# PEER key scores of the second token block moved to another PSUM bank, and the end-of-layer sum-of-squares reworked (scratch target, partial-sum columns)

A Trainium2 kernel in raw Bass, reviewed for correctness before it was run.

## The reference

~~~python
import jax
import jax.numpy as jnp
from jax import lax
import numpy as np
D_MODEL = 2048
BATCH = 1
SEQ = 256
DEPTH = 2
D_MIX = D_MODEL
ATTN_HEAD_DIM = 64
ATTN_Q_HEADS = (D_MIX // 2) // ATTN_HEAD_DIM
ATTN_KV_HEADS = ATTN_Q_HEADS // 8
ATTN_Q_WIDTH = ATTN_Q_HEADS * ATTN_HEAD_DIM
ATTN_KV_WIDTH = ATTN_KV_HEADS * ATTN_HEAD_DIM
WINDOW = 128
ATTN_BLOCK = WINDOW
ROPE_THETA = 10000.0
HGRN_HEAD_DIM = 128
HGRN_HEADS = (D_MIX // 4) // HGRN_HEAD_DIM
HGRN_WIDTH = HGRN_HEADS * HGRN_HEAD_DIM
MLSTM_HEAD_DIM = 128
MLSTM_HEADS = (D_MIX // 4) // MLSTM_HEAD_DIM
MLSTM_WIDTH = MLSTM_HEADS * MLSTM_HEAD_DIM
MLSTM_CONV = 4
CHUNK = 64
IN_SIZES = (ATTN_Q_WIDTH, ATTN_KV_WIDTH, ATTN_KV_WIDTH,
            HGRN_WIDTH, HGRN_WIDTH, HGRN_WIDTH, HGRN_WIDTH,
            2 * MLSTM_WIDTH, MLSTM_WIDTH, MLSTM_WIDTH, MLSTM_HEADS, MLSTM_HEADS)
IN_DIM = sum(IN_SIZES)
MIX_OUT = ATTN_Q_WIDTH + HGRN_WIDTH + MLSTM_WIDTH
PEER_HEADS = 8
PEER_NKEYS = 128
PEER_EXPERTS = PEER_NKEYS * PEER_NKEYS
PEER_TOPK = 16
PEER_KEY_DIM = 256
PEER_TOKEN_BLOCK = 128
NORM_EPS = 1e-6
NEG_BIG = -1e30
TINY = 1e-30
kernel_name = "hymba_hgrn2_mlstm_swa_peer_trunk"
def rms_norm(x, g):
    xf = x.astype(jnp.float32)
    y = xf * lax.rsqrt(jnp.mean(xf * xf, axis=-1, keepdims=True) + NORM_EPS)
    return (y * g.astype(jnp.float32)).astype(x.dtype)
def split_cols(t, sizes):
    return jnp.split(t, np.cumsum(sizes)[:-1].tolist(), axis=-1)
def rotary(x, pos):
    half = x.shape[-1] // 2
    inv = ROPE_THETA ** (-jnp.arange(half, dtype=jnp.float32) / half)
    ang = pos.astype(jnp.float32)[:, None] * inv[None, :]
    cos = jnp.cos(ang)[None, :, None, :]
    sin = jnp.sin(ang)[None, :, None, :]
    xf = x.astype(jnp.float32)
    x1, x2 = xf[..., :half], xf[..., half:]
    return jnp.concatenate([x1 * cos - x2 * sin, x2 * cos + x1 * sin], axis=-1).astype(x.dtype)
def causal_depthwise_conv(x, w):
    k_width, s = w.shape[0], x.shape[1]
    xp = jnp.pad(x, ((0, 0), (k_width - 1, 0), (0, 0)))
    return sum(xp[:, j:j + s] * w[j] for j in range(k_width))
def to_chunks(t, c):
    b, s, h = t.shape[:3]
    t = t.reshape((b, s // c, c, h) + t.shape[3:])
    return jnp.moveaxis(t, (1, 3), (0, 2))
def from_chunks(t):
    t = jnp.moveaxis(t, (0, 2), (1, 3))
    b, n, c, h, d = t.shape
    return t.reshape(b, n * c, h, d)
def sliding_window_attention(q, k, v, sinks):
    b, s, hq, dh = q.shape
    hkv = k.shape[2]
    g = hq // hkv
    w = ATTN_BLOCK
    n = s // w
    qb = q.reshape(b, n, w, hkv, g, dh)
    def band(t):
        tb = t.reshape(b, n, w, hkv, dh)
        prev = jnp.pad(tb, ((0, 0), (1, 0), (0, 0), (0, 0), (0, 0)))[:, :-1]
        return jnp.concatenate([prev, tb], axis=2)
    kb, vb = band(k), band(v)
    logits = jnp.einsum('bnqhgd,bnkhd->bnhgqk', qb, kb).astype(jnp.float32) * (dh ** -0.5)
    qi = jnp.arange(w)[:, None]
    kj = jnp.arange(2 * w)[None, :]
    rel = qi + w - kj
    blk = jnp.arange(n)[:, None, None]
    valid = (rel >= 0) & (rel < WINDOW) & (blk * w - w + kj >= 0)
    logits = jnp.where(valid[None, :, None, None], logits, NEG_BIG)
    sink = jnp.broadcast_to(sinks.astype(jnp.float32).reshape(1, 1, hkv, g, 1, 1),
                            logits.shape[:-1] + (1,))
    probs = jax.nn.softmax(jnp.concatenate([logits, sink], axis=-1), axis=-1)[..., :-1]
    out = jnp.einsum('bnhgqk,bnkhd->bnqhgd', probs.astype(v.dtype), vb)
    return out.reshape(b, s, hq * dh)
def hgrn2_chunkwise(q, k, v, log_f):
    b, s, h, dk = q.shape
    dv = v.shape[-1]
    qc, kc, vc, ac = (to_chunks(t.astype(jnp.float32), CHUNK) for t in (q, k, v, log_f))
    causal = jnp.tril(jnp.ones((CHUNK, CHUNK), dtype=bool))[:, :, None]
    def step(state, inp):
        qi, ki, vi, ai = inp
        cum = jnp.cumsum(ai, axis=2)
        o_inter = jnp.einsum('bhtk,bhkv->bhtv', qi * jnp.exp(cum), state)
        rel = jnp.where(causal, cum[:, :, :, None, :] - cum[:, :, None, :, :], NEG_BIG)
        scores = jnp.einsum('bhtk,bhsk,bhtsk->bhts', qi, ki, jnp.exp(rel))
        o_intra = jnp.einsum('bhts,bhsv->bhtv', scores, vi)
        last = cum[:, :, -1]
        k_dec = ki * jnp.exp(last[:, :, None, :] - cum)
        state = jnp.exp(last)[..., None] * state + jnp.einsum('bhsk,bhsv->bhkv', k_dec, vi)
        return state, o_inter + o_intra
    init = jnp.zeros((b, h, dk, dv), jnp.float32)
    _, out = lax.scan(step, init, (qc, kc, vc, ac))
    return from_chunks(out)
def mlstm_chunkwise(q, k, v, i_pre, log_f):
    b, s, h, dk = q.shape
    dv = v.shape[-1]
    qc, kc, vc, ic, fc = (to_chunks(t.astype(jnp.float32), CHUNK) for t in (q, k, v, i_pre, log_f))
    causal = jnp.tril(jnp.ones((CHUNK, CHUNK), dtype=bool))
    def step(carry, inp):
        c_st, n_st, m = carry
        qi, ki, vi, ii, fi = inp
        cum = jnp.cumsum(fi, axis=-1)
        log_d = jnp.where(causal, cum[..., :, None] - cum[..., None, :] + ii[..., None, :], NEG_BIG)
        log_inter = cum + m[..., None]
        m_t = jnp.maximum(jnp.max(log_d, axis=-1), log_inter)
        w_intra = jnp.exp(log_d - m_t[..., None])
        w_inter = jnp.exp(log_inter - m_t)
        qk = jnp.einsum('bhtd,bhsd->bhts', qi, ki) * w_intra
        num = jnp.einsum('bhts,bhsv->bhtv', qk, vi) \
            + w_inter[..., None] * jnp.einsum('bhtd,bhdv->bhtv', qi, c_st)
        den = jnp.sum(qk, axis=-1) + w_inter * jnp.einsum('bhtd,bhd->bht', qi, n_st)
        h_out = num / jnp.maximum(jnp.abs(den), jnp.exp(-m_t))[..., None]
        last = cum[..., -1]
        log_w = last[..., None] - cum + ii
        m_new = jnp.maximum(last + m, jnp.max(log_w, axis=-1))
        w_s = jnp.exp(log_w - m_new[..., None])
        decay = jnp.exp(last + m - m_new)
        c_new = decay[..., None, None] * c_st + jnp.einsum('bhs,bhsd,bhsv->bhdv', w_s, ki, vi)
        n_new = decay[..., None] * n_st + jnp.einsum('bhs,bhsd->bhd', w_s, ki)
        return (c_new, n_new, m_new), h_out
    init = (jnp.zeros((b, h, dk, dv), jnp.float32), jnp.zeros((b, h, dk), jnp.float32),
            jnp.zeros((b, h), jnp.float32))
    _, out = lax.scan(step, init, (qc, kc, vc, ic, fc))
    return from_chunks(out)
def hybrid_mixer(h, w_in, w_out, sinks, lower_bound, hgrn_gain, conv_w, i_bias, f_bias):
    b, s, _ = h.shape
    pos = jnp.arange(s)
    (qa, ka, va, qh, fh, ih, gh, qkm, vm, om, im, fm) = split_cols(h @ w_in, IN_SIZES)
    qa = rotary(qa.reshape(b, s, ATTN_Q_HEADS, ATTN_HEAD_DIM), pos)
    ka = rotary(ka.reshape(b, s, ATTN_KV_HEADS, ATTN_HEAD_DIM), pos)
    va = va.reshape(b, s, ATTN_KV_HEADS, ATTN_HEAD_DIM)
    y_attn = sliding_window_attention(qa, ka, va, sinks)
    hs = (b, s, HGRN_HEADS, HGRN_HEAD_DIM)
    fz = fh.astype(jnp.float32)
    lb = lower_bound.astype(jnp.float32)
    f_gate = lb + (1.0 - lb) * jax.nn.sigmoid(fz)
    log_f = jnp.log(jnp.maximum(f_gate, TINY))
    k_h = (1.0 - lb) * jax.nn.sigmoid(-fz)
    o_h = hgrn2_chunkwise(jax.nn.silu(qh).reshape(hs), k_h.reshape(hs), ih.reshape(hs), log_f.reshape(hs))
    y_hgrn = rms_norm(o_h.astype(h.dtype), hgrn_gain.reshape(HGRN_HEADS, HGRN_HEAD_DIM))
    y_hgrn = y_hgrn.reshape(b, s, HGRN_WIDTH) * jax.nn.silu(gh)
    qk = jax.nn.silu(causal_depthwise_conv(qkm, conv_w))
    qm, km = jnp.split(qk, 2, axis=-1)
    ms = (b, s, MLSTM_HEADS, MLSTM_HEAD_DIM)
    o_m = mlstm_chunkwise(qm.reshape(ms), (km * MLSTM_HEAD_DIM ** -0.5).reshape(ms), vm.reshape(ms),
                          im + i_bias, jax.nn.log_sigmoid((fm + f_bias).astype(jnp.float32)))
    y_mlstm = jax.nn.sigmoid(om) * o_m.reshape(b, s, MLSTM_WIDTH).astype(h.dtype)
    y = jnp.concatenate([y_attn, y_hgrn, y_mlstm], axis=-1)
    return y @ w_out
def peer_ffn(x, w_query, sub_keys, expert_u, expert_v):
    b, s, d = x.shape
    xt = x.reshape(-1, d)
    t = xt.shape[0]
    q = (xt @ w_query).reshape(t, PEER_HEADS, 2, PEER_KEY_DIM // 2)
    s1 = jnp.einsum('thd,hnd->thn', q[:, :, 0], sub_keys[0]).astype(jnp.float32)
    s2 = jnp.einsum('thd,hnd->thn', q[:, :, 1], sub_keys[1]).astype(jnp.float32)
    v1, i1 = lax.top_k(s1, PEER_TOPK)
    v2, i2 = lax.top_k(s2, PEER_TOPK)
    cand = (v1[..., :, None] + v2[..., None, :]).reshape(t, PEER_HEADS, PEER_TOPK * PEER_TOPK)
    cidx = (i1[..., :, None] * PEER_NKEYS + i2[..., None, :]).reshape(t, PEER_HEADS, PEER_TOPK * PEER_TOPK)
    top_s, sel = lax.top_k(cand, PEER_TOPK)
    idx = jnp.take_along_axis(cidx, sel, axis=-1)
    gate = jax.nn.softmax(top_s, axis=-1)
    def block(args):
        xb, ib, gb = args
        pre = jnp.einsum('td,thkd->thk', xb, expert_u[ib])
        act = jax.nn.gelu(pre.astype(jnp.float32), approximate=False) * gb
        return jnp.einsum('thk,thkd->td', act.astype(xb.dtype), expert_v[ib])
    nb = t // PEER_TOKEN_BLOCK
    out = lax.map(block, (xt.reshape(nb, PEER_TOKEN_BLOCK, d),
                          idx.reshape(nb, PEER_TOKEN_BLOCK, PEER_HEADS, PEER_TOPK),
                          gate.reshape(nb, PEER_TOKEN_BLOCK, PEER_HEADS, PEER_TOPK)))
    return out.reshape(b, s, d)
def setup_inputs(seed: int = 0) -> dict:
    key = jax.random.key(seed)
    ks = jax.random.split(key, 17)
    def nrm(k, shape, scale):
        return jax.random.normal(k, shape, jnp.float32) * scale
    return {
        'x': nrm(ks[0], (BATCH, SEQ, D_MODEL), 1.0),
        'norm_mix': 1.0 + nrm(ks[1], (DEPTH, D_MODEL), 0.02),
        'w_in': nrm(ks[2], (DEPTH, D_MODEL, IN_DIM), D_MODEL ** -0.5),
        'w_out': nrm(ks[3], (DEPTH, MIX_OUT, D_MODEL), MIX_OUT ** -0.5),
        'attn_sinks': nrm(ks[4], (DEPTH, ATTN_Q_HEADS), 0.5),
        'hgrn_lb_logits': nrm(ks[5], (DEPTH, HGRN_WIDTH), 0.5),
        'hgrn_out_norm': 1.0 + nrm(ks[6], (DEPTH, HGRN_WIDTH), 0.02),
        'mlstm_conv': nrm(ks[7], (DEPTH, MLSTM_CONV, 2 * MLSTM_WIDTH), MLSTM_CONV ** -0.5),
        'mlstm_i_bias': nrm(ks[8], (DEPTH, MLSTM_HEADS), 0.1),
        'mlstm_f_bias': jnp.linspace(3.0, 6.0, MLSTM_HEADS, dtype=jnp.float32)[None, :]
                        + nrm(ks[9], (DEPTH, MLSTM_HEADS), 0.1),
        'norm_ffn': 1.0 + nrm(ks[10], (DEPTH, D_MODEL), 0.02),
        'peer_query': nrm(ks[11], (DEPTH, D_MODEL, PEER_HEADS * PEER_KEY_DIM), D_MODEL ** -0.5),
        'peer_sub_keys': nrm(ks[12], (DEPTH, 2, PEER_HEADS, PEER_NKEYS, PEER_KEY_DIM // 2),
                             (PEER_KEY_DIM // 2) ** -0.5),
        'peer_u': nrm(ks[13], (DEPTH, PEER_EXPERTS, D_MODEL), D_MODEL ** -0.5),
        'peer_v': nrm(ks[14], (DEPTH, PEER_EXPERTS, D_MODEL), PEER_TOPK ** -0.5),
        'norm_final': 1.0 + nrm(ks[15], (D_MODEL,), 0.02),
    }
def reference(x, norm_mix, w_in, w_out, attn_sinks, hgrn_lb_logits, hgrn_out_norm, mlstm_conv,
              mlstm_i_bias, mlstm_f_bias, norm_ffn, peer_query, peer_sub_keys, peer_u, peer_v,
              norm_final):
    p = jax.nn.softmax(hgrn_lb_logits.astype(jnp.float32), axis=0)
    lower_bounds = jnp.cumsum(p, axis=0) - p[0:1]
    for l in range(DEPTH):
        h = rms_norm(x, norm_mix[l])
        x = x + hybrid_mixer(h, w_in[l], w_out[l], attn_sinks[l], lower_bounds[l], hgrn_out_norm[l],
                             mlstm_conv[l], mlstm_i_bias[l], mlstm_f_bias[l])
        h = rms_norm(x, norm_ffn[l])
        x = x + peer_ffn(h, peer_query[l], peer_sub_keys[l], peer_u[l], peer_v[l])
    return rms_norm(x, norm_final)
_drawn_inputs = setup_inputs
def setup_inputs(seed=0):
    import zlib
    import numpy as np
    out = dict(_drawn_inputs(seed))
    spreads = {}
    factors = {'attn_sinks': 4.618,
     'hgrn_out_norm': 3.004,
     'mlstm_i_bias': 22.761,
     'norm_final': 7.534,
     'norm_ffn': 2.808}
    for name, (base, spread) in spreads.items():
        noise = np.random.default_rng([zlib.crc32(name.encode()), seed]).standard_normal(out[name].shape)
        drawn = base * np.exp(spread * noise) if base else spread * noise
        out[name] = jnp.asarray(drawn.astype(out[name].dtype))
    for name, factor in factors.items():
        out[name] = (out[name] * factor).astype(out[name].dtype)
    return out
~~~

## The kernel before

This version failed with a data race:

~~~text
PsumBankConflict: PSUM bank conflict (core 0): DVE READ(PS) and the earlier Activation READ(PS) both use PSUM bank 5, partitions 0-31, and nothing orders them: the earlier instruction is Activation instruction #194 and engine DVE is only synchronized with Activation instructions through #192. Two engines may not access one 2048-byte PSUM bank within the same 32-partition quadrant at the same time, reads included and whether or not their bytes overlap (here partitions 0-127 on Activation and 0-127 on DVE): the bank is one single-ported RAM per partition and the hardware does not arbitrate. On trn2 the NEFF runs to completion and NRT reports TRAINIUM_NC_ERROR_TYPE_PSUM_COLLISION (NRT_EXEC_COMPLETED_WITH_ERR, code 1004), a colliding read can return corrupted data and a colliding Activation or DVE write is mostly dropped; measured for every pairing of a PE write, an Activation read or write and a DVE read or write in one block, clean across quadrants and across banks. Order the two with a semaphore wait, or put them on different banks. (neuron-cc's scheduler fences such pairs, in a pass concourse does not run; Tile serializes the accesses to each PSUM bank.)
Prior Instruction I-10134 : ACT Activation wait:S[keyed]>=2 out=[dt.float32@work_set+14592:[[16384, 128], [1, 256]]] in=[dt.float32@PS_set+2816:[[4096, 128], [1, 256]], 0, 1, 0] func=ActivationFunctionType.Copy  update:S[scores_kept]++1
[cut]
~~~

Parts that the change does not touch are left out, as marked.

~~~python
from contextlib import ExitStack
import numpy as np
import concourse.bass as bass
from concourse import mybir
ALU = mybir.AluOpType
ACT = mybir.ActivationFunctionType
F32 = mybir.dt.float32
F32R = mybir.dt.float32r
U32 = mybir.dt.uint32
I32 = mybir.dt.int32
AX_X = mybir.AxisListType.X
P = 128
SEQ, D, DEPTH = 256, 2048, 2
NB = SEQ // P
NC = D // P
EPS, NEG, TINY = 1e-6, -1e30, 1e-30
DH, NQ, NKV = 64, 16, 2
NH = 4
CONV = 4
HEADS, NKEYS, TOPK = 8, 128, 16
EXPERTS = NKEYS * NKEYS
FLOOR = 2.0 ** -60
COLS = dict(qa=0, ka=1024, va=1152, qh=1280, fh=1792, ih=2304, gh=2816, qkm=3328, vm=4352, om=4864, gates=5376)
SLABS = [("fh", COLS["fh"], 512), ("qh", COLS["qh"], 512), ("kv", COLS["ka"], 256 + 2 * NH), ("qa0", 0, 512),
         ("qa1", 512, 512), ("qkm0", COLS["qkm"], 512), ("qkm1", COLS["qkm"] + 512, 512),
         ("ih", COLS["ih"], 512), ("vm", COLS["vm"], 512), ("gh", COLS["gh"], 512), ("om", COLS["om"], 512)]
NS = len(SLABS)
KV = [name for name, _, _ in SLABS].index("kv")
NO = D // 512
QC = NC // 4
IN_PIECES, PIECES = 4 * NS, 4 * (NS + NO)
RAWS, HIS, LOS = 2, 3, 2
QP = 4
QPIECES = HEADS // 2 * QP
QTAKES = HEADS // 2
LEVELS = [64, 32, 16, 8, 4, 2, 1]
NL = len(LEVELS)
LEVEL_STEP = [9] + [10 + i for i in range(1, NL + 1)]
BATCHES = [(1, 0, 4), (1, 4, 4), (1, 8, 4), (1, 12, 4), (0, 0, 8), (0, 8, 8)]
NBATCH = len(BATCHES)
GROUPS = HEADS * NB
PICKS = HEADS * TOPK
URING, VRING, TILES = 6, 4, 6
U_ROWS, V_ROWS = GROUPS * TOPK, GROUPS * TOPK
U_SLOT = [len(range(i, U_ROWS, URING)) for i in range(URING)]
TILE_SLOT = [len(range(i, NKEYS, TILES)) for i in range(TILES)]
DENSE = D // 2
TAIL = 4
BATCH = 4
NHOT = P // BATCH
FIRST_LANDED = 6
CONST = {}
# ... lines 53 to 57 left out
NCONST = _at
KEPT = P + NKEYS
# ... lines 60 to 86 left out
def trunk(nc, x, norm_mix, w_in, w_out, attn_sinks, hgrn_lb_logits, hgrn_out_norm, mlstm_conv, mlstm_i_bias,
          mlstm_f_bias, norm_ffn, peer_query, peer_sub_keys, peer_u, peer_v, norm_final, consts, out):
    with ExitStack() as ctx:
        def sb(name, shape, dt=F32):
            return ctx.enter_context(nc.sbuf_tensor(name, shape, dt))
        def signal(name, per_layer, start=0):
            return Signal(ctx.enter_context(nc.semaphore(name)), per_layer, start)
# ... lines 94 to 110 left out
        PS = ctx.enter_context(nc.psum_tensor("PS", [P, 8, 512], F32))
# ... lines 112 to 180 left out
        A = [late[:, 0:NKEYS * P].rearrange("p (i t) -> p i t", i=NKEYS), work[:].rearrange("p (i t) -> p i t", i=NKEYS)]
# ... lines 182 to 343 left out
        def _(sp):
            sp.dma_start(lb_rows, hgrn_lb_logits.rearrange("l (h p) -> (l h) p", p=P)).then_inc(const_loaded.sem, 16)
            sp.dma_start(cst[:, 0:KEPT], consts[:, 0:KEPT]).then_inc(const_loaded.sem, 16)
            sp.dma_start(xs[:, 0, :], x[0, 0:P, :]).then_inc(x_loaded[0].sem, 16)
            for l in range(DEPTH):
                def load_piece(p):
# ... lines 350 to 363 left out
                if l == 0:
                    sp.dma_start(xs[:, 1, :], x[0, P:2 * P, :]).then_inc(x_loaded[1].sem, 16)
                stop_until(sp, "sp", tiles_used.sem, tiles_used.upto(l, 0) if l == 0 else tiles_used.upto(l - 1, 16))
                load_piece(0)
# ... lines 368 to 424 left out
            for b, n, part in ((0, 2, slice(0, D)), (1, 4, slice(0, D // 2)), (1, 6, slice(D // 2, D))):
                sp.wait_ge(normed.sem, normed.upto(DEPTH, n))
                sp.dma_start(out[0, b * P:(b + 1) * P, part], hn[:, b, part]).then_inc(stored.sem, 16)
            sp.wait_ge(stored.sem, 16 * 3)
        @block.tensor
        def _(pe):
# ... lines 431 to 439 left out
            def turn_mix(l, f):
                g, b = mix_tile(f)
                if l > 0 and f == 0:
                    pe.wait_ge(sumsq_ready.sem, sumsq_ready.upto(l - 1, 2))
                if b == 1:
                    pe.wait_ge(turned_dve.sem, turned_dve.upto(l, f - 3))
# ... lines 446 to 470 left out
            for l in range(DEPTH):
# ... lines 472 to 476 left out
                def level(i):
# ... lines 478 to 487 left out
                    else:
# ... lines 489 to 491 left out
                        L = LEVELS[i]
# ... lines 493 to 576 left out
                def m_attend():
                    pe.wait_ge(m_weighted.sem, m_weighted.upto(l, 1))
                    pe.wait_ge(drained.sem, drained.upto(l, 9))
                    for b in range(NB):
                        for h in range(NH):
                            for kb in range(b + 1):
                                w = mp[:, h, b * P:(b + 1) * P] if kb == 0 else mp[:, h, SEQ:SEQ + P]
                                mm = pe.matmul(weighted[:, 2 * b + h // 2, h % 2, :], w, vaug[:, kb, h, :], start=(kb == 0), stop=(kb == b))
                    mm.then_inc(m_out.sem, 1)
# ... lines 586 to 595 left out
                def probs_step(n):
                    def go():
                        turn_probs(n)
                        if n + 1 < NBATCH:
                            scores(n + 1)
                    return go
                steps = {}
                steps[0] = conv_weights
# ... lines 604 to 615 left out
                def turn_mixed(g):
                    pe.wait_ge(mixed.sem, mixed.upto(l, g - 1))
                    for b in range(NB):
                        if g > 2:
                            pe.wait_ge(turned_dve.sem, turned_dve.upto(l, 8 + NB * (g - 1) + b + 1))
                        transposed(2 + b, hn, g, b)
                steps[42] = hgrn_attend
                steps[IN_PIECES] = lambda: turn_mixed(2)
# ... lines 624 to 631 left out
                for p in range(IN_PIECES):
                    if p % 4 == 0 and p >= 8:
                        pe.wait_ge(drained.sem, drained.upto(l, p // 4 - 1))
                    project(l, p)
                    steps.get(p, nothing)()
                def turn_block(g, b):
                    for i in range(4):
                        c = 4 * g + i
                        t = pe.transpose(PS[:, slab_bank(g, b), i * P:(i + 1) * P], hn[:, b, c * P:(c + 1) * P], ident)
                    t.then_inc(turned.sem, 1)
                def turn_slab(g):
# ... lines 643 to 654 left out
                for p in range(IN_PIECES, PIECES):
                    o = p // 4 - NS
                    if p % 4 == 0 and o == 1:
                        pe.wait_ge(drained.sem, drained.upto(l, NS))
                    if p % 4 == 0 and o >= 2:
                        pe.wait_ge(out_taken.sem, out_taken.upto(l, o - 1))
                    if o == 0:
# ... lines 662 to 664 left out
                    if p == IN_PIECES + 5:
                        pe.wait_ge(keys_loaded.sem, keys_loaded.upto(l, 16))
                        for f in range(4):
                            for i in range(4):
                                mm = pe.transpose(PS[:, 4 + f, i * P:(i + 1) * P], keys[:, 4 * f + i, :], ident)
                            mm.then_inc(keys_turned.sem, 1)
                    if p >= PIECES - 4 and p < PIECES - 1:
                        turn_slab(p - (PIECES - 4))
                ht = [m[:].bitcast(F32R) for m in hT]
                q_out = PS[:, 6:8, :].rearrange("p b (m t) -> p (b m) t", m=2)
                first_w = [[m[s][:].rearrange("p (c n) -> p c n", c=NC // 2).bitcast(F32R) for m in (hi, lo)] for s in range(2)]
                def first_block(b, cs, parts):
                    for c in cs:
                        for x, y in parts:
                            mm = pe.matmul(PS[:, 2 + b, 0:256], ht[x][:, c, b * P:(b + 1) * P], first_w[c // (NC // 2)][y][:, c % (NC // 2), :],
                                           start=(c == 0 and (x, y) == (0, 0)), stop=(c == NC - 1 and (x, y) == (1, 0)))
                    return mm
                def turn_first(b):
                    pe.wait_ge(first_natural.sem, first_natural.upto(l, b + 1))
                    for s in range(2):
                        t = pe.transpose(PS[:, 6, s * SEQ + b * P:s * SEQ + (b + 1) * P],
                                         qp_odd[:, (2 * b + s) * P:(2 * b + s + 1) * P], ident)
                    t.then_inc(first_turned.sem, 1)
                def key_first(b):
                    pe.wait_ge(first_taken.sem, first_taken.upto(l, b + 1))
                    pe.wait_ge(top_taken.sem, top_taken.upto(l, b))
                    for s in range(2):
                        mm = pe.matmul(PS[:, 5, (2 * b + s) * P:(2 * b + s + 1) * P], qpT[0][:, s * SEQ + b * P:s * SEQ + (b + 1) * P],
                                       keysT[:, s * HEADS, :], start=True, stop=True)
                    mm.then_inc(first_keyed.sem, 1)
                def query_odd(s):
                    pe.wait_ge(wq_lo_ready.sem, wq_lo_ready.upto(l, 3 + s))
                    for i in range(NC // 2):
                        c = NC // 2 * s + i
                        for m in range(2):
                            mm = products(q_out[:, 2 + m, :], [x[:, i, m * P:(m + 1) * P] for x in first_w[s]], [x[:, c, :] for x in ht],
                                          c == 0 and m == 0, c == NC - 1 and m == 1)
                    mm.then_inc(query_done.sem, 1)
                def query(i, q):
                    pe.wait_ge(wq_lo_ready.sem, wq_lo_ready.upto(l, QP * i + QP + q + 1))
                    w = [m[:].rearrange("p (c n) -> p c n", c=QC).bitcast(F32R) for m in (hi[q % 2], lo[q % 2])]
                    for j in range(QC):
                        c = QC * q + j
                        for m in range(4):
                            mm = products(q_out[:, m, :], [x[:, j, m * P:(m + 1) * P] for x in w], [x[:, c, :] for x in ht],
                                          c == 0 and m % 2 == 0, c == NC - 1 and m % 2 == 1)
                    mm.then_inc(query_done.sem, 1)
                def key_scores(h):
                    pe.wait_ge(query_taken.sem, query_taken.upto(l, h // 2 + 1))
                    pe.wait_ge(top_taken.sem, top_taken.upto(l, h))
                    pe.wait_ge(scores_kept.sem, scores_kept.upto(l, h))
                    for b in range(NB):
                        for s in range(2):
                            mm = pe.matmul(PS[:, 5, (2 * b + s) * P:(2 * b + s + 1) * P],
                                           qpT[h % 2][:, s * SEQ + b * P:s * SEQ + (b + 1) * P],
                                           keysT[:, s * HEADS + h, :], start=True, stop=True)
                    mm.then_inc(keyed.sem, 1)
                def turn_picks(b):
                    pe.wait_ge(act_ready.sem, act_ready.upto(l, b + 1))
                    for w, m in enumerate((pre[:, b, :], i12[:, b, 0, :], i12[:, b, 1, :])):
                        t = pe.transpose(PS[:, 4, w * P:(w + 1) * P], m, ident)
                    t.then_inc(picks_turned.sem, 1)
                def build(b, n):
                    m = b * NHOT + n
                    if b == 0:
                        pe.wait_ge(hot0_ready.sem, hot0_ready.upto(l, n + 1))
                    else:
                        pe.wait_ge(hot1_ready.sem, hot1_ready.upto(l, n + 1))
                    if m >= 2:
                        pe.wait_ge(evicted.sem, evicted.upto(l, m - 1))
                    for u in range(BATCH):
                        mm = pe.matmul(PS[:, 6 + n % 2, u * NKEYS:(u + 1) * NKEYS], hot[:, n % 2, 0, u, :], hot[:, n % 2, 1, u, :],
                                       start=True, stop=True)
                    mm.then_inc(built.sem, 1)
                def dense(i, b):
                    for o in range(2):
                        mm = pe.matmul(PS[:, 2 * b + o, :], A[b][:, i, :], vtile[i % TILES][:, o * 512:(o + 1) * 512],
                                       start=(i == 0), stop=(i == NKEYS - 1))
                    return mm
                def tile_landed(i):
                    pe.wait_ge(tile_loaded[i % TILES].sem, tile_loaded[i % TILES].upto(l, 16 * (i // TILES + 1)))
# ... lines 746 to 795 left out
        def _(act):
            def take_tile(n, f, g, b):
                act.wait_ge(turned.sem, n + 1)
                act.activation(hT[0][:, 4 * g:4 * g + 4, b * P:(b + 1) * P].bitcast(F32R),
                               bank(4 + f % 4).rearrange("p (c t) -> p c t", c=4), ACT.Copy).then_inc(turned_act.sem, 1)
            def take_mix(l, fs):
                for f in fs:
                    take_tile(turned.upto(l, f), f, *mix_tile(f))
            def round_piece(l, p):
# ... lines 805 to 807 left out
                elif p == 0:
                    act.wait_ge(tiles_used.sem, tiles_used.upto(l, 0) if l == 0 else tiles_used.upto(l - 1, 48))
                act.activation(hi[p % HIS][:, 0:width(p)].bitcast(F32R), landing(p)[:, 0:width(p)], ACT.Copy
                               ).then_inc(hi_ready.sem, 1)
            act.wait_ge(logits_ready.sem, 1)
# ... lines 813 to 815 left out
            act.wait_ge(x_loaded[0].sem, 16)
            act.activation(hn[:, 0, :], xs[:, 0, :], ACT.Square, accum_out=ss[:, 0:1]).then_inc(sumsq_ready.sem, 1)
            act.wait_ge(var_ready.sem, 1)
            act.activation(rms[:, 0:1], ss[:, 0:1], ACT.Sqrt).then_inc(std_ready.sem, 1)
            take_mix(0, range(2))
            act.wait_ge(x_loaded[1].sem, 16)
            act.activation(hn[:, 1, :], xs[:, 1, :], ACT.Square, accum_out=ss[:, 1:2]).then_inc(sumsq_ready.sem, 1)
            act.wait_ge(var_ready.sem, 2)
            act.activation(rms[:, 1:2], ss[:, 1:2], ACT.Sqrt).then_inc(std_ready.sem, 1)
            take_mix(0, range(2, 4))
            round_piece(0, 0)
            take_mix(0, range(4, 8))
            for l in range(DEPTH):
# ... lines 829 to 872 left out
                def batch_exps(n):
# ... lines 874 to 884 left out
                    act.wait_ge(probs_turned.sem, probs_turned.upto(l, n + 1))
                    act.activation(probsT, bank(4, 2), ACT.Copy).then_inc(probs_taken.sem, 1)
                drain(0)
                round_to(7)
# ... lines 889 to 907 left out
                act.wait_ge(qk_turned.sem, qk_turned.upto(l, 3))
                act.activation(kT.rearrange("p k t -> p (k t)"), bank(4), ACT.Copy).then_inc(qk_taken_act.sem, 1)
                batch_exps(0)
                drain(5)
# ... lines 912 to 926 left out
                def take_mixed(g):
# ... lines 928 to 930 left out
                    for b in range(NB):
                        if g < 2:
                            act.activation(hT[0][:, 4 * g:4 * g + 4, b * P:(b + 1) * P].bitcast(F32R),
                                           hn[:, b, 512 * g:512 * (g + 1)].rearrange("p (c t) -> p c t", c=4), ACT.Copy
                                           ).then_inc(turned_act.sem, 1)
                        else:
                            take_tile(turned.upto(l, 8 + NB * (g - 2) + b), 2 + b, g, b)
                round_to(45)
                act.wait_ge(hgrn_out.sem, hgrn_out.upto(l, 1))
                act.activation(osq.rearrange("p b h n -> p (b h n)"), bank(4, 2), ACT.Square).then_inc(hgrn_sq.sem, 1)
                take_mixed(0)
                act.wait_ge(hgrn_var.sem, hgrn_var.upto(l, 1))
# ... lines 943 to 951 left out
                for f in range(4):
                    act.wait_ge(keys_turned.sem, keys_turned.upto(l, f + 1))
                    act.activation(keysT[:, 4 * f:4 * f + 4, :].rearrange("p a n -> p (a n)"), bank(4 + f), ACT.Copy
                                   ).then_inc(keys_taken.sem, 1)
                def round_first(j):
# ... lines 957 to 963 left out
                    act.activation(hi[s][:].rearrange("p (c n) -> p c n", c=NC // 2).bitcast(F32R),
                                   first_raw[r][:, s * NC // 2:(s + 1) * NC // 2, :], ACT.Copy).then_inc(wq_hi_ready.sem, 1)
                def round_query(i, q):
                    j = QP * i + QP + q
# ... lines 968 to 973 left out
                    act.wait_ge(query_done.sem, query_done.upto(l, j - 1))
                    act.activation(hi[q % 2][:].bitcast(F32R), query_landing(j), ACT.Copy).then_inc(wq_hi_ready.sem, 1)
                def square_block(o, b):
                    return act.activation(squares[:, b, o * 512:(o + 1) * 512], xs[:, b, o * 512:(o + 1) * 512], ACT.Square,
                                          accum_out=ssq[:, b, o:o + 1])
                def square(o):
                    act.wait_ge(out_taken.sem, out_taken.upto(l, o + 1))
                    for b in range(NB):
                        square_block(o, b)
                def take_block(g, b):
                    act.wait_ge(turned.sem, turned.upto(l, 12 + NB * g + b + 1))
                    act.activation(hT[0][:, 4 * g:4 * g + 4, b * P:(b + 1) * P].bitcast(F32R),
                                   bank(slab_bank(g, b)).rearrange("p (c t) -> p c t", c=4), ACT.Copy).then_inc(turned_act.sem, 1)
                def take_slab(g):
                    act.wait_ge(pieces_used.sem, pieces_used.upto(l, PIECES - 3 + g))
                    for b in range(NB):
                        take_block(g, b)
                def take_natural(b):
                    act.activation(qp_odd[:, b * SEQ:(b + 1) * SEQ], PS[:, 2 + b, 0:SEQ], ACT.Copy).then_inc(first_natural.sem, 1)
                def take_first(b):
                    act.wait_ge(first_turned.sem, first_turned.upto(l, b + 1))
                    q, t = (x.rearrange("p (s t) -> p s t", s=2)[:, :, b * P:(b + 1) * P] for x in (qpT[0], bank(6)))
                    act.activation(q, t, ACT.Copy).then_inc(first_taken.sem, 1)
                act.activation(rms[:], ones[:, 0:NB], ACT.Sqrt)
                for o in range(NO - 1):
# ... lines 999 to 1014 left out
                act.wait_ge(last_taken.sem, last_taken.upto(l, 2))
                square_block(NO - 1, 1).then_inc(sumsq_ready.sem, 1)
                round_first(2)
                act.wait_ge(query_done.sem, query_done.upto(l, 2))
                take_natural(1)
                round_first(3)
                take_first(1)
                act.wait_ge(var_ready.sem, var_ready.upto(l, 1))
                act.activation(rms[:], ss[:], ACT.Sqrt).then_inc(std_ready.sem, 1)
                def take_odd():
                    act.wait_ge(query_done.sem, query_done.upto(l, 4))
                    act.activation(qpT[1], bank(7), ACT.Copy).then_inc(query_taken.sem, 1)
                def take_query(i):
                    act.wait_ge(query_done.sem, query_done.upto(l, QP * i + 2 * QP))
                    act.activation(qpT[0], bank(6), ACT.Copy)
                    act.activation(qpT[1], bank(7), ACT.Copy).then_inc(query_taken.sem, 1)
                def keep_scores(h):
                    if h == 0:
                        act.wait_ge(first_keyed.sem, first_keyed.upto(l, 2))
                        act.wait_ge(wq_lo_ready.sem, wq_lo_ready.upto(l, 4))
                    else:
                        act.wait_ge(keyed.sem, keyed.upto(l, h))
                    act.activation(scores1[:, h, :], PS[:, 5, 2 * P:4 * P], ACT.Copy).then_inc(scores_kept.sem, 1)
                def gate_exp(b):
                    act.wait_ge(tops_ready.sem, tops_ready.upto(l, b + 1))
                    act.activation(tops[:, b, :], tops[:, b, :], ACT.Exp, scale=rstd[:, b:b + 1]).then_inc(gate_exped.sem, 1)
                def gelu(b):
                    act.wait_ge(dotted.sem, dotted.upto(l, b + 1))
                    act.activation(pre[:, b, :], pre[:, b, :], ACT.Gelu, scale=rstd[:, b:b + 1]).then_inc(gelued.sem, 1)
                def take_picks(b):
                    act.wait_ge(picks_turned.sem, picks_turned.upto(l, b + 1))
                    if b == 0:
                        act.activation(turned_picks[:, 0, :], PS[:, 4, 0:P], ACT.Copy)
                        act.activation(turned_picks[:, 1:3, :], PS[:, 4, P:3 * P].rearrange("p (w t) -> p w t", w=2), ACT.Copy, scale=-1.0)
                        act.drain().then_inc(picks_taken.sem, 1)
                    else:
                        act.activation(turned_picks, PS[:, 4, 0:3 * P].rearrange("p (w t) -> p w t", w=3), ACT.Copy
                                       ).then_inc(picks_taken.sem, 1)
                def make_hot(n):
                    if n >= 2:
                        act.wait_ge(built.sem, built.upto(l, n - 1))
                    for w, source in ((0, 2), (1, 1)):
                        for u in range(BATCH):
                            t = BATCH * n + u
                            act.activation(hot[:, n % 2, w, u, :], const("iota"), ACT.Abs, bias=turned_picks[:, source, t:t + 1])
                    act.drain()
                    both = hot[:, n % 2].rearrange("p w u n -> p (w u n)")
                    act.activation(both, both, ACT.Relu, bias=1.0, scale=-1.0)
                    act.drain()
                    for u in range(BATCH):
                        t = BATCH * n + u
                        a = act.activation(hot[:, n % 2, 1, u, :], hot[:, n % 2, 1, u, :], ACT.Copy, scale=turned_picks[:, 0, t:t + 1])
                    a.then_inc(hot0_ready.sem, 1)
                def evict(b, n):
                    act.wait_ge(built.sem, built.upto(l, b * NHOT + n + 1))
                    act.activation(A[b][:, :, BATCH * n:BATCH * (n + 1)], PS[:, 6 + n % 2, :].rearrange("p (u i) -> p i u", u=BATCH), ACT.Copy
                                   ).then_inc(evicted.sem, 1)
                def square_part(b, a, n, k):
                    return act.activation(PS[:, 4:6, :].rearrange("p r n -> p (r n)")[:, 0:n], xs[:, b, a:a + n], ACT.Square,
                                          accum_out=ssq[:, b, k:k + 1])
                take_odd()
                keep_scores(0)
                for i in range(HEADS // 2 - 1):
                    round_query(i, 0)
                    round_query(i, 1)
                    keep_scores(2 * i + 1)
                    round_query(i, 2)
                    round_query(i, 3)
                    take_query(i)
                    keep_scores(2 * i + 2)
                keep_scores(HEADS - 1)
                gate_exp(0)
                gelu(0)
                take_picks(0)
                make_hot(0)
                for n in range(1, NHOT):
                    make_hot(n)
                    evict(0, n - 1)
                evict(0, NHOT - 1)
                gate_exp(1)
                gelu(1)
                take_picks(1)
                for n in range(NHOT):
                    evict(1, n)
                act.activation(rms[:], ones[:, 0:NB], ACT.Sqrt)
                if l + 1 < DEPTH:
                    round_piece(l + 1, 0)
                for b in range(NB):
                    act.wait_ge(upper_final.sem, upper_final.upto(l, b + 1))
                    square_part(b, DENSE, DENSE, 2)
                act.wait_ge(x0_final.sem, x0_final.upto(l, 1))
                square_part(0, 0, DENSE, 0).then_inc(sumsq_ready.sem, 1)
                act.wait_ge(var_ready.sem, var_ready.upto(l, 2))
                act.activation(rms[:, 0:1], ss[:, 0:1], ACT.Sqrt).then_inc(std_ready.sem, 1)
                for o in range(2):
                    act.wait_ge(x1_final.sem, x1_final.upto(l, o + 1))
                    a = square_part(1, 512 * o, 512, o)
                a.then_inc(sumsq_ready.sem, 1)
                if l + 1 < DEPTH:
                    take_mix(l + 1, range(4))
                act.wait_ge(var_ready.sem, var_ready.upto(l, 3))
                act.activation(rms[:, 1:2], ss[:, 1:2], ACT.Sqrt).then_inc(std_ready.sem, 1)
                if l + 1 < DEPTH:
                    take_mix(l + 1, range(4, 8))
                    round_piece(l + 1, 1)
        @block.gpsimd
        def _(pool):
            experts = peer_u.rearrange("l e d -> (l e) d")
            halves_v = peer_v.rearrange("l e (c n) -> (l e c) n", c=2)
            for l in range(DEPTH):
                def fetch_u(r):
                    b, k = r // PICKS, r % PICKS
                    if r == 0:
                        pool.wait_ge(eight_ready.sem, eight_ready.upto(l, 1))
                    elif r == URING - 2:
                        pool.wait_ge(wq_lo_ready.sem, wq_lo_ready.upto(l, 1))
                    elif r == URING - 1:
                        stop_until(pool, "pool", wq_lo_ready.sem, wq_lo_ready.upto(l, 3))
                    if k % TOPK == 0 and r > 0:
                        pool.wait_ge(idx_ready.sem, idx_ready.upto(l, r // TOPK + 1))
                    elif r == TOPK // 2:
# ... lines 1136 to 1154 left out
        def _(dve):
            def bc(ap, shape):
                return ap.to_broadcast(shape)
            for s in (u_free, v_free, gain_used, wq_lo_ready, small_used, top_taken, idx_ready):
                dve.sem_inc(s.sem, s.start)
            dve.memset(ones[:], 1.0)
# ... lines 1161 to 1170 left out
            for i in range(DEPTH):
                dve.tensor_tensor(z[:, i, :], z[:, i, :], lbt[:, 0, :], ALU.subtract)
            dve.drain().then_inc(logits_ready.sem, 1)
            dve.wait_ge(logits_exped.sem, 1)
            dve.tensor_tensor(lbt[:, 0, :], z[:, 0, :], z[:, 1, :], ALU.add)
            dve.drain()
            dve.reciprocal(lbt[:, 1, :], lbt[:, 0, :])
            dve.drain()
            for i in range(DEPTH):
                dve.tensor_tensor(lbt[:, 2 + i, :], z[:, i, :], lbt[:, 1, :], ALU.mult)
            dve.drain()
            dve.tensor_tensor(lbt[:, 0, :], lbt[:, 2, :], lbt[:, 3, :], ALU.add)
            dve.drain()
            dve.tensor_tensor(z[:, 0, :], lbt[:, 2, :], lbt[:, 2, :], ALU.subtract)
            dve.tensor_tensor(z[:, 1, :], lbt[:, 0, :], lbt[:, 2, :], ALU.subtract)
            dve.drain()
            dve.tensor_scalar(lb_all[:, 1], z, -1.0, 1.0, ALU.mult, ALU.add)
            dve.drain()
            def variance(b, stage):
                dve.wait_ge(sumsq_ready.sem, stage)
                cols = slice(b, b + 1)
                dve.tensor_reduce(ss[:, cols], ssq[:, cols, 0:3], AX_X, ALU.add)
                dve.drain()
                dve.tensor_scalar(ss[:, cols], ss[:, cols], 1.0 / D, EPS, ALU.mult, ALU.add).then_inc(var_ready.sem, 1)
            def invert(b, stage):
                cols = slice(0, NB) if b is None else slice(b, b + 1)
                dve.wait_ge(std_ready.sem, stage)
                dve.reciprocal(rstd[:, cols], rms[:, cols])
                dve.drain()
            def normalise(l, b):
                dve.wait_ge(gain_loaded.sem, gain_loaded.upto(l, 16))
                n = D // 2 if b == 0 else 512
                for a in range(0, D, n):
                    dve.scalar_tensor_tensor(out=hn[:, b, a:a + n], in0=xs[:, b, a:a + n], scalar=rstd[:, b:b + 1], in1=gain[:, a:a + n],
                                             op0=ALU.mult, op1=ALU.mult).then_inc(normed.sem, 1)
                if b == 1:
                    dve.drain().then_inc(gain_used.sem, 1)
            def take_tile(n, f, g, b):
                hi_part, lo_part = (h[:, 4 * g:4 * g + 4, b * P:(b + 1) * P] for h in hT)
                dve.wait_ge(turned_act.sem, n + 1)
                dve.tensor_tensor(lo_part.bitcast(F32R), bank(4 + f % 4).rearrange("p (c t) -> p c t", c=4), hi_part, ALU.subtract).then_inc(turned_dve.sem, 1)
            def take_mix(l, fs):
                for f in fs:
# ... lines 1214 to 1220 left out
            def first_variance(b):
                dve.wait_ge(sumsq_ready.sem, b + 1)
                dve.tensor_scalar(ss[:, b:b + 1], ss[:, b:b + 1], 1.0 / D, EPS, ALU.mult, ALU.add).then_inc(var_ready.sem, 1)
            first_variance(0)
            invert(0, 1)
# ... lines 1226 to 1233 left out
            for l in range(DEPTH):
# ... lines 1235 to 1249 left out
                dve.wait_ge(drained.sem, drained.upto(l, 1))
                dve.tensor_tensor(kk, kk, bc(lb[:, 1, :].unsqueeze(2), [P, NH, SEQ]), ALU.mult)
                for h in range(NH):
                    dve.tensor_scalar(cum[:, h, :], cum[:, h, :], lb[:, 1, h:h + 1], lb[:, 0, h:h + 1], ALU.mult, ALU.add)
# ... lines 1254 to 1268 left out
                def halves(a, L):
                    a = a.rearrange("p h t -> p (h t)").rearrange("p (g u) -> p g u", u=2 * L)
                    return a[:, :, 0:L], a[:, :, L:2 * L]
                def difference(i):
                    w = wts[i % 2]
                    if i < NL:
                        L = LEVELS[i]
                        (cl, cr), (wl, wr) = halves(cum, L), halves(w, L)
                        m = bc(cl[:, :, L - 1:L], [P, NH * SEQ // (2 * L), L])
                        dve.tensor_tensor(wl, m, cl, ALU.subtract)
                        d = dve.tensor_tensor(wr, cr, m, ALU.subtract)
# ... lines 1280 to 1282 left out
                def weigh(i):
# ... lines 1284 to 1287 left out
                    if i < NL:
                        L = LEVELS[i]
                        right, left = ([halves(a, L)[r] for a in (o, x, w)] for o, x, r in ((qa_w, silq, 1), (kk_w, kk, 0)))
                    else:
                        right, left = ([a[:, :, t] for a in (o, x, w)]
                                       for o, x, t in ((qa_w, silq, slice(P, SEQ)), (kk_w, kk, slice(0, P))))
                    dve.tensor_tensor(*right, ALU.mult)
                    dve.tensor_tensor(*left, ALU.mult).then_inc(level_ops.sem, 1)
# ... lines 1296 to 1348 left out
                R = [rows[0:NH, r, :] for r in range(6)]
# ... lines 1350 to 1419 left out
                def take_attended(n):
                    b, h0, nh = BATCHES[n]
                    split_to(29 + 2 * n)
                    dve.wait_ge(attended.sem, attended.upto(l, n + 1))
                    dve.tensor_copy(hn[:, b, h0 * DH:(h0 + nh) * DH], PS[:, 4, 0:nh * DH]).then_inc(attn_taken.sem, 1)
                def convolve(i):
                    dve.wait_ge(drained.sem, drained.upto(l, 6 + i // 2))
# ... lines 1427 to 1533 left out
                def take_out(o):
                    cols = slice(o * 512, (o + 1) * 512)
                    dve.wait_ge(pieces_used.sem, pieces_used.upto(l, 4 * (NS + o + 1)))
                    dve.tensor_tensor(xs[:, :, cols], xs[:, :, cols], pair(NS + o), ALU.add).then_inc(out_taken.sem, 1)
                    dve.drain()
                    dve.wait_ge(gain_loaded.sem, gain_loaded.upto(l, 32))
                    dve.tensor_tensor(hn[:, :, cols], xs[:, :, cols], bc(ffn_gain[:, cols].unsqueeze(1), [P, NB, 512]),
                                      ALU.mult).then_inc(slab_ready.sem, 1)
                def take_last(b):
                    cols = slice((NO - 1) * 512, D)
                    dve.tensor_tensor(xs[:, b, cols], xs[:, b, cols], pair(NS + NO - 1)[:, b, :], ALU.add).then_inc(last_taken.sem, 1)
                    dve.drain()
                    dve.tensor_tensor(hn[:, b, cols], xs[:, b, cols], ffn_gain[:, cols], ALU.mult).then_inc(last_ready.sem, 1)
                def take_block(g, b):
                    hi_part, lo_part = (h[:, 4 * g:4 * g + 4, b * P:(b + 1) * P] for h in hT)
# ... lines 1549 to 1569 left out
                def mean_square():
                    dve.wait_ge(sumsq_ready.sem, sumsq_ready.upto(l, 1))
                    dve.tensor_reduce(ss[:], ssq[:], AX_X, ALU.add)
                    dve.drain()
                    dve.tensor_scalar(ss[:], ss[:], 1.0 / D, EPS, ALU.mult, ALU.add).then_inc(var_ready.sem, 1)
                def top16(vals, idx, src, spare):
                    dve.max(vals[:, 0:8], src)
                    dve.drain()
# ... lines 1578 to 1594 left out
                def choose_first(g):
# ... lines 1596 to 1600 left out
                    else:
                        dve.wait_ge(scores_kept.sem, scores_kept.upto(l, h + 1))
                    top_keys(g, 0)
                def choose_second(g):
                    top_keys(g, 1)
                    d = dve.drain()
                    if g < HEADS:
                        d.then_inc(top_taken.sem, 1)
                    dve.tensor_tensor(cand.rearrange("p (i j) -> p i j", i=TOPK), bc(topv[:, 0, :].unsqueeze(2), k3),
                                      bc(topv[:, 1, :].unsqueeze(1), k3), ALU.add)
# ... lines 1611 to 1639 left out
                def choose_early():
# ... lines 1641 to 1646 left out
                    dve.drain()
                    dve.wait_ge(sumsq_ready.sem, sumsq_ready.upto(l, 1))
                    choose_halves(0, slice(0, 8))
                    choose_rows(0, slice(0, 8)).then_inc(eight_ready.sem, 1)
# ... lines 1651 to 1806 left out
_INS = ["x", "norm_mix", "w_in", "w_out", "attn_sinks", "hgrn_lb_logits", "hgrn_out_norm", "mlstm_conv", "mlstm_i_bias",
        "mlstm_f_bias", "norm_ffn", "peer_query", "peer_sub_keys", "peer_u", "peer_v", "norm_final"]
def kernel(**inputs):
# ... lines 1810 to 1818 left out
    for name, a in arrays.items():
        args.append(nc.dram_tensor(name, a.shape, _mybir.dt.from_np(a.dtype), kind="ExternalInput").ap())
    out = nc.dram_tensor("out_dram", (1, SEQ, D), F32, kind="ExternalOutput").ap()
# ... lines 1822 to 1825 left out
~~~

## The change

The key scores of the two token blocks used to share PSUM bank 5, where VectorE searches block 0 while ScalarE copies block 1 to `scores1`. The change puts block 1 in bank 0, so each reader has its own bank, and it drops a wait that only protected the shared bank. At the end of a layer, the lower-half squares of block 1 go to a dead part of `hn`, so PE can begin the next layer's transposes in banks 4 to 7. The partial sums are packed into columns that are all freshly written: two for block 0 and three for block 1.

~~~diff
--- before.py
+++ after.py
@@ -686,11 +686,12 @@
                                          qp_odd[:, (2 * b + s) * P:(2 * b + s + 1) * P], ident)
                     t.then_inc(first_turned.sem, 1)
                 def key_first(b):
                     pe.wait_ge(first_taken.sem, first_taken.upto(l, b + 1))
-                    pe.wait_ge(top_taken.sem, top_taken.upto(l, b))
+                    if b == 0:
+                        pe.wait_ge(top_taken.sem, top_taken.upto(l, 0))
                     for s in range(2):
-                        mm = pe.matmul(PS[:, 5, (2 * b + s) * P:(2 * b + s + 1) * P], qpT[0][:, s * SEQ + b * P:s * SEQ + (b + 1) * P],
+                        mm = pe.matmul(PS[:, 5 - 5 * b, s * P:(s + 1) * P], qpT[0][:, s * SEQ + b * P:s * SEQ + (b + 1) * P],
                                        keysT[:, s * HEADS, :], start=True, stop=True)
                     mm.then_inc(first_keyed.sem, 1)
                 def query_odd(s):
                     pe.wait_ge(wq_lo_ready.sem, wq_lo_ready.upto(l, 3 + s))
@@ -714,9 +715,9 @@
                     pe.wait_ge(top_taken.sem, top_taken.upto(l, h))
                     pe.wait_ge(scores_kept.sem, scores_kept.upto(l, h))
                     for b in range(NB):
                         for s in range(2):
-                            mm = pe.matmul(PS[:, 5, (2 * b + s) * P:(2 * b + s + 1) * P],
+                            mm = pe.matmul(PS[:, 5 - 5 * b, s * P:(s + 1) * P],
                                            qpT[h % 2][:, s * SEQ + b * P:s * SEQ + (b + 1) * P],
                                            keysT[:, s * HEADS + h, :], start=True, stop=True)
                     mm.then_inc(keyed.sem, 1)
                 def turn_picks(b):
@@ -1033,9 +1034,9 @@
                         act.wait_ge(first_keyed.sem, first_keyed.upto(l, 2))
                         act.wait_ge(wq_lo_ready.sem, wq_lo_ready.upto(l, 4))
                     else:
                         act.wait_ge(keyed.sem, keyed.upto(l, h))
-                    act.activation(scores1[:, h, :], PS[:, 5, 2 * P:4 * P], ACT.Copy).then_inc(scores_kept.sem, 1)
+                    act.activation(scores1[:, h, :], PS[:, 0, 0:2 * P], ACT.Copy).then_inc(scores_kept.sem, 1)
                 def gate_exp(b):
                     act.wait_ge(tops_ready.sem, tops_ready.upto(l, b + 1))
                     act.activation(tops[:, b, :], tops[:, b, :], ACT.Exp, scale=rstd[:, b:b + 1]).then_inc(gate_exped.sem, 1)
                 def gelu(b):
@@ -1069,9 +1070,11 @@
                     act.wait_ge(built.sem, built.upto(l, b * NHOT + n + 1))
                     act.activation(A[b][:, :, BATCH * n:BATCH * (n + 1)], PS[:, 6 + n % 2, :].rearrange("p (u i) -> p i u", u=BATCH), ACT.Copy
                                    ).then_inc(evicted.sem, 1)
                 def square_part(b, a, n, k):
-                    return act.activation(PS[:, 4:6, :].rearrange("p r n -> p (r n)")[:, 0:n], xs[:, b, a:a + n], ACT.Square,
+                    act.drain()
+                    spare = hn[:, 1, a:a + n] if b == 1 and a < DENSE else PS[:, 4:6, :].rearrange("p r n -> p (r n)")[:, 0:n]
+                    return act.activation(spare, xs[:, b, a:a + n], ACT.Square,
                                           accum_out=ssq[:, b, k:k + 1])
                 take_odd()
                 keep_scores(0)
                 for i in range(HEADS // 2 - 1):
@@ -1100,16 +1103,16 @@
                 if l + 1 < DEPTH:
                     round_piece(l + 1, 0)
                 for b in range(NB):
                     act.wait_ge(upper_final.sem, upper_final.upto(l, b + 1))
-                    square_part(b, DENSE, DENSE, 2)
+                    square_part(b, DENSE, DENSE, 0)
                 act.wait_ge(x0_final.sem, x0_final.upto(l, 1))
-                square_part(0, 0, DENSE, 0).then_inc(sumsq_ready.sem, 1)
+                square_part(0, 0, DENSE, 1).then_inc(sumsq_ready.sem, 1)
                 act.wait_ge(var_ready.sem, var_ready.upto(l, 2))
                 act.activation(rms[:, 0:1], ss[:, 0:1], ACT.Sqrt).then_inc(std_ready.sem, 1)
                 for o in range(2):
                     act.wait_ge(x1_final.sem, x1_final.upto(l, o + 1))
-                    a = square_part(1, 512 * o, 512, o)
+                    a = square_part(1, 512 * o, 512, 1 + o)
                 a.then_inc(sumsq_ready.sem, 1)
                 if l + 1 < DEPTH:
                     take_mix(l + 1, range(4))
                 act.wait_ge(var_ready.sem, var_ready.upto(l, 3))
@@ -1188,9 +1191,9 @@
             dve.drain()
             def variance(b, stage):
                 dve.wait_ge(sumsq_ready.sem, stage)
                 cols = slice(b, b + 1)
-                dve.tensor_reduce(ss[:, cols], ssq[:, cols, 0:3], AX_X, ALU.add)
+                dve.tensor_reduce(ss[:, cols], ssq[:, cols, 0:2 + b], AX_X, ALU.add)
                 dve.drain()
                 dve.tensor_scalar(ss[:, cols], ss[:, cols], 1.0 / D, EPS, ALU.mult, ALU.add).then_inc(var_ready.sem, 1)
             def invert(b, stage):
                 cols = slice(0, NB) if b is None else slice(b, b + 1)
~~~

## The check

The check is the build for the chip, then a run in the instruction-level simulator with its race detector on. The run must end, and the outputs must be finite and agree with the reference within bounds. The ways it can end:

A. it passes
B. a data race: two accesses to the same memory (SBUF, PSUM or DRAM) that nothing orders, a PSUM bank conflict among them
C. a semaphore race: a wait that different increments can meet, or an increment or clear that is not ordered with a wait and can change what the wait sees
D. deadlock or hang: instructions wait on each other for ever, whether the build finds the cycle, the simulator stops, or the run times out
E. NaN or inf turns up in an output or on the way
F. wrong values: finite, but they differ from the reference by more than the check allows
G. a read of memory that was never written or still holds another tile's data, or an access out of bounds
H. the build refuses the kernel: no space, an operand or instruction that the hardware rules do not allow, or a check of the builder such as low-precision accumulation
I. the chip stops the program with an error

## The review, before the run

**The reported conflict.** `keyed` releases two readers of one head. VectorE scans block 0 and ScalarE runs `keep_scores`. With `PS[:, 5 - 5 * b, s * P:(s + 1) * P]`, block 0 stays at bank 5, columns 0-255, the place it had before. Block 1 goes to bank 0, columns 0-255, and `PS[:, 0, 0:2 * P]` reads exactly that. The PSUM page's bank-by-quadrant rule is now met, because the two readers use different banks.

**Bank 0 before the scores.**
- Slabs appear to alternate between bank pairs, so output slab 14 uses banks 0 and 1, and VectorE reads them in `take_last`.
- ScalarE waits `last_taken.upto(l, 2)`, then runs `take_natural(1)`. PE's `turn_first(1)` follows, then `take_first(1)`.
- `key_first(1)` waits `first_taken.upto(l, 2)`, so both `take_last` reads precede its write.
- If a last-slab transpose also used bank 0, its readers are done, because `first_block` needs both parts of `hT`.

**Bank 0 between heads.** `key_scores(h)` waits `scores_kept.upto(l, h)` for bank 0 and `top_taken.upto(l, h)` for bank 5. The counts match: 8 keeps per layer, and 8 `top_taken` increments (`if g < HEADS`).

**Bank 0 after the scores.** `dense(0, 0)` needs `A[0]`, which `evict(0, n)` fills. Those evictions come after `keep_scores(7)` in ScalarE's order.

**The dropped wait.** `key_first(1)` no longer touches bank 5, so it need not wait for head 0's search. The next bank 5 write is `key_scores(1)`, which waits `top_taken.upto(l, 1)`. Removing a wait cannot add a cycle. `keep_scores(0)` still has `first_keyed` 2 and `wq_lo_ready` 4 in front of its write to `scores1`.

**`qpT` reuse.** `take_query(i)` overwrites both parts only after `keep_scores(2i)` and `keep_scores(2i+1)`, which wait for PE's reads.

**Scratch for squares.**
- Three squares still write banks 4 and 5: both upper halves and block 0's lower half. PE's next-layer `turn_mix` waits `sumsq_ready.upto(l - 1, 2)`, which fires on the last of them.
- Block 1's lower squares run after that release, when PE may fill bank 4. They now write `hn[:, 1, a:a + n]`.
- VectorE's dots on `hn` end before `gelu(1)`, which waits `dotted` 2. Should gathered rows share that space, both `upper_final` waits come first.
- `normalise(l + 1, 1)` overwrites it only after the final `std_ready`. PE meanwhile reads block 0 of `hn`.
- The new `act.drain()` orders the repeated writes of the shared scratch.

**Partial-sum columns.** Block 0 writes column 0 (upper) and 1 (lower), and `0:2 + b` sums two. Block 1 writes 0, 1 and 2, and sums three. Each set covers 2048 elements once. The old block 0 sum also took in column 1, last visibly written by the FFN's `square_block`. `mean_square` read the old contents before `var_ready.upto(l, 1)`, on which ScalarE waits. The three `sumsq_ready` increments per layer are unchanged.

**Shapes and flags.** Each score matmul fills 128 columns with `start=True, stop=True`; nothing accumulates across the groups that share a bank, so the bank-wide clear does no harm. ScalarE may write 1024 fp32 across two banks. All dtypes are fp32.

**Later stages.** `build` waits `evicted.upto(l, m - 1)` before it reuses bank 6 or 7, and `make_hot` waits `built.upto(l, n - 1)`. ScalarE makes hot `n` before it evicts `n - 1`, so there is no cycle.

**Least trust.** The weakest point is the claim that bank 0 is idle throughout the eight heads. The VectorE code for the expert dots is not shown; a product scratch in banks 0-3 would meet PE's writes there. In-place products in the gather ring seem likelier. The earlier run also stopped in the score stage, so the code after it has less evidence behind it.

Chances: A 0.62, B 0.14, C 0.03, D 0.05, E 0.02, F 0.08, G 0.03, H 0.02, I 0.01.

Forecast: A.

## The result

The version passed the check. It also gave the right result on a Trainium2 chip.

## Why

**The reported conflict.** The ScalarE instruction in the message reads `PS_set+2816`, and 2816 = 5·512 + 256. That is bank 5 from column 256, the old `PS[:, 5, 2 * P:4 * P]` in `keep_scores`. Its wait `S[keyed]>=2` fits head 1 of layer 0, if `keyed` starts at 1. VectorE read the same bank, presumably block 0 (its address is cut from the message), with nothing to order the two. Now `PS[:, 5 - 5 * b, s * P:(s + 1) * P]` gives bank 5 for `b = 0` and bank 0 for `b = 1`, and ScalarE reads `PS[:, 0, 0:2 * P]`. The Trainium skill ("PSUM — Partial Sum Buffer") puts the collision at one bank and one 32-partition quadrant, so two reads in different banks need no order to avoid it.

**Head 0.** The old `key_first(1)` waited for `top_taken.upto(l, b)` with `b = 1`. As `keep_scores(0)` waits for `first_keyed` 2, ScalarE's copy of head 0 came after VectorE's search of block 0. Later heads had no such link on the printed lines. The wait could go because `key_first(1)` moved to bank 0 in the same change. Had it been dropped alone, no printed line would have kept PE from writing bank 5 under VectorE's reads.

**Writers and readers must move together.** Three places name the new address: `key_first`, `key_scores` and `keep_scores`. Had `key_first` stayed at bank 5, `scores1[:, 0, :]` would have received whatever bank 0 held. Had the column stayed at `(2 * b + s) * P`, the scores would lie at 256 to 511 and the copy at 0 to 255 would miss them.

**Reuse between heads.** PE refills both banks in `key_scores(h)` only after `top_taken.upto(l, h)` for bank 5 and `scores_kept.upto(l, h)` for bank 0. Without the second, PE could overwrite bank 0 during ScalarE's copy.

**Bank 0's neighbours in time.** ScalarE waits for `last_taken.upto(l, 2)` before `take_natural(1)`, whose output leads through `turn_first(1)` and `take_first(1)` to `key_first(1)`. At the other end, `dense(i, 0)` needs `A[0]`, filled by evictions that stand after `keep_scores(HEADS - 1)` in ScalarE's code.

**Scratch for the squares.** PE may start the next layer's transposes after `sumsq_ready.upto(l - 1, 2)`. The three squares that still write banks 4 and 5 precede that increment. The two lower squares of block 1 follow it; in the old form they wrote bank 4, which no wait printed in `turn_mix` kept PE from filling by then. They now write `hn[:, 1, 0:512]` and `hn[:, 1, 512:1024]`. `normalise` for block 1 scales by `rstd[:, 1:2]`, which `invert` makes from the `std_ready` that follows both; the calls themselves are among the lines left out.

**Partial sums.** Block 0 writes columns 0 and 1, block 1 writes 0, 1 and 2, and `0:2 + b` reads exactly those. With the old slice `0:3`, block 0 also adds a column not written in this round: column 1 in the old numbering, column 2 in the new. Either was last visibly written by `square_block` before the FFN result was added. Unless a line left out clears it, the values would be finite but wrong.

**Not settled.** The old version stopped in the score stage, so the old scratch and the old column layout never got a verdict. No run shows whether each of those two edits was needed, nor whether the added `act.drain()` was. The bank map of the output slabs and the VectorE code for the expert dots are among the lines left out; the run reported no clash with bank 0, but does not show which line prevents one.

## On a chip

A simulator pass leaves open the timing on silicon and PSUM forms that the simulator may treat more kindly, such as one ScalarE write of 1024 fp32 across banks 4 and 5. The Trainium skill ("SBUF — State Buffer") lists a measured ScalarE fp32 PSUM write whose second block, one 2 KiB row on, lands in the next bank; one unbroken run over the border is not listed. The hardware does not arbitrate a bank collision but reports error 1004 and may return wrong data, as the Trainium skill ("PSUM — Partial Sum Buffer") states. Here the chip run gave the right result, and nothing printed reports a collision.

## The review in hindsight

The forecast was right. The step that decided it was "because the two readers use different banks", followed by the check of bank 0 before, between and after the heads. The point of least trust, a possible VectorE use of banks 0-3 during the dots, did not materialise.

Two things are thin. The review calls the dropped wait safe because bank 5 is no longer touched, but does not say that this wait was also what ordered head 0's two readers in the old version. Decoding `+2816` and `S[keyed]>=2` would have placed the failure, which the review does trace to `keyed` and `keep_scores`, at a later head than 0. And "ScalarE may write 1024 fp32 across two banks" is stated without naming its support; the nearest is the measured write named under On a chip, which is not quite the same form. The old code used the same form, but its run stopped before reaching it.

## What to carry to other kernels

When two engines read one PSUM bank within the same 32-partition quadrant after the same signal, either order the reads or give each reader its own bank; disjoint columns do not help. When moving a result to another bank, list every writer and reader of the new address, then check who used that bank just before, who uses it in between (an open accumulation group there would lose its bits to a `start=True`) and who uses it just after. A wait that guarded the old bank must not be dropped ahead of the move, and even with the move, check what else leaned on it. When partial-sum columns are renumbered, check that the reduction covers exactly the columns written in this round.
